# A change to a kernel

A Trainium2 kernel in Tile. Each change is traced through the code before it is run; then its result is given, and at the end why.

## The inputs

From the reference program:

~~~python
D_MODEL = 1024
BATCH = 1
SEQ = 256
DEPTH = 1
CHUNK = 64
N_META = 16
BLOCK = math.gcd(N_META, CHUNK)
N_MIXERS = 2
N_LAYERS_A = (DEPTH + N_MIXERS - 1) // N_MIXERS
N_LAYERS_B = DEPTH // N_MIXERS
EPS = 1e-6
D_FF = 2816
A_HEADS = 8
A_DK = D_MODEL // 2 // A_HEADS
A_DV = D_MODEL // A_HEADS
A_CONV = 4
A_QK = A_HEADS * A_DK
A_V = A_HEADS * A_DV
A_COLS = 2 * A_QK + 2 * A_V + 2 * A_HEADS
B_HEADS = 8
B_DK = 128
B_DV = D_MODEL // B_HEADS
B_F = B_HEADS * B_DK
B_I = B_HEADS * B_DV
B_COLS = 2 * B_F + 2 * B_I
DEPTH_2 = 2
N_A_LAYERS = DEPTH_2 // 2
N_B_LAYERS = DEPTH_2 - N_A_LAYERS
NEG_INF = -1e30
GDN_QK_HEADS = 8
GDN_V_HEADS = 16
GDN_HEAD_DIM = 128
GDN_QK_DIM = GDN_QK_HEADS * GDN_HEAD_DIM
GDN_V_DIM = GDN_V_HEADS * GDN_HEAD_DIM
GDN_CONV_DIM = 2 * GDN_QK_DIM + GDN_V_DIM
GDN_IN_DIM = GDN_CONV_DIM + GDN_V_DIM + 2 * GDN_V_HEADS
GDN_CONV_WIDTH = 4
GDN_CHUNK = 64
SWA_Q_HEADS = 16
SWA_KV_HEADS = 4
SWA_GROUP = SWA_Q_HEADS // SWA_KV_HEADS
SWA_WINDOW = 128
def setup_inputs(seed=0):
    out = dict(first_inputs(seed))
    for name, value in second_inputs(seed + 1).items():
        if name != "x":
            out[name + "_2"] = value
    return out
def setup_inputs(seed=0):
    import zlib
    import numpy as np
    out = dict(_drawn_inputs(seed))
    spreads = {}
    factors = {'a_conv_b': 3.451,
     'a_norm_w_2': 4.205,
     'a_out_norm_w_2': 6.774,
     'kv_norm_w_2': 8.0,
     'b_norm_w_2': 8.0,
     'b_sinks_2': 197.091,
     'ffn_norm_w_2': 4.184,
     'ffn_conv_b_2': 4.063,
     'final_norm_w_2': 22.533,
     'rel_bias_table_2': 3.201}
    for name, (base, spread) in spreads.items():
        noise = np.random.default_rng([zlib.crc32(name.encode()), seed]).standard_normal(out[name].shape)
        drawn = base * np.exp(spread * noise) if base else spread * noise
        out[name] = jnp.asarray(drawn.astype(out[name].dtype))
    for name, factor in factors.items():
        out[name] = (out[name] * factor).astype(out[name].dtype)
    return out
~~~

## The kernel

This version passes the check below. Parts that the changes do not touch are left out, as marked.

~~~python
import math
from contextlib import ExitStack, contextmanager
import numpy as np
import concourse.bass as bass
import concourse.tile as tile
from concourse import mybir
from concourse._compat import with_exitstack
F32 = mybir.dt.float32
F32R = mybir.dt.float32r
I32 = mybir.dt.int32
AF = mybir.ActivationFunctionType
ALU = mybir.AluOpType
AX = mybir.AxisListType
PSUM = bass.MemoryType.PSUM
DRAM = bass.MemoryType.DRAM
D = 1024
KD = 8
NM = 16
SEQ = 256
TT = NM + SEQ
KF = 22
EPS = 1e-6
NEG = -1e30
G_COL = 0
AC_W = 96
AC_B = AC_W + 32
GC_W = AC_B + 8
FC_W = GC_W + 128
FC_B = FC_W + 2 * 132
# ... lines 30 to 38 stand in the diff
NKC = 512
class Weave:
    def __init__(self, pe, dve):
        self.pe, self.fill_dve = pe, dve
        self.now = self.dve = self.block = self.pool = 0.0
        self.done, self.fillers, self.chains, self.active, self.delayed = set(), [], [], [], []
        self.free = [0.0] * 8
    def mark(self, *name):
        self.done.add(name)
    def work(self, d, after=0.0):
        self.dve = max(self.dve, self.now + after) + d
        return self.dve
    def later(self, gen, t):
        self.delayed.append([t, gen])
    def gate(self, depth):
        while self.now < self.free[-depth]:
            yield self.free[-depth]
    def step(self):
        while self.fillers:
            try:
                r = next(self.fillers[0])
            except StopIteration:
                self.fillers.pop(0)
                return True
            self.block = 1e9
            if r is None:
                self.now += self.pe
                self.work(self.fill_dve)
                return True
            if isinstance(r, float):
                self.block = r
# ... lines 70 to 72 left out
    def advance(self, c, pool):
        try:
            cost, lat, d = next(c[1])
            self.now += cost
            c[0] = (self.work(d) if d else self.now) + lat
        except StopIteration:
            pool.remove(c)
    def need(self, name):
        while name not in self.done:
            ready = [c for c in self.delayed if c[0] <= self.now]
            if ready:
                self.advance(ready[0], self.delayed)
            elif not self.step():
                self.now = min([c[0] for c in self.delayed] + [self.block])
    def run(self, conc):
        while self.chains or self.active or self.delayed or self.fillers:
            for c in list(self.chains):
                if len(self.active) < conc and all(d in self.done for d in c[0]):
                    self.active.append([self.now, c[1]])
                    self.chains.remove(c)
            pick = None
            for pool in (self.delayed, self.active):
                for c in pool:
                    if pick is None and c[0] <= self.now:
                        pick = (c, pool)
            if pick is not None:
                self.advance(*pick)
            elif not self.step():
                self.now = min([c[0] for c in self.delayed + self.active] + [self.block])
@with_exitstack
def stack_kernel(ctx, tc, w, xt, cols, rows, gw, baw, rel, kc, kb, out):
    nc = tc.nc
    V, S, P_, T_ = nc.vector, nc.scalar, nc.gpsimd, nc.tensor
    const = ctx.enter_context(tc.tile_pool(name="const", bufs=1))
    wraw = ctx.enter_context(tc.tile_pool(name="wraw", bufs=4))
    wspl = ctx.enter_context(tc.tile_pool(name="wspl", bufs=5))
    act_p = ctx.enter_context(tc.tile_pool(name="act", bufs=1))
    wk = ctx.enter_context(tc.tile_pool(name="wk", bufs=2))
    sm = ctx.enter_context(tc.tile_pool(name="sm", bufs=2))
    pp = ctx.enter_context(tc.tile_pool(name="pp", bufs=1, space=PSUM))
    rot = [0]
    def ps_mm(tag=None):
        if tag is None:
            rot[0] += 1
            tag = "st" if rot[0] % 3 == 0 else "mm"
        return pp.tile([128, 512], F32, name=tag, tag=tag, bufs=2 if tag == "st" else 4)
    def ps_ax():
        return pp.tile([128, 512], F32, name="ax", tag="ax", bufs=2)
    def after(first, then):
# ... lines 122 to 127 stand in the diff
    whole = {}
    def in_extra(u):
        return state["extra"] is not None and u < state["end"] and u % 8 in (1, 4, 7)
    def load_half(u, raw=None):
        if raw is None:
            raw = whole.get(u)
            if raw is None:
                raw = wraw.tile([128, 1024], F32, name="raw", tag="raw")
            lastw[0] = nc.sync.dma_start(out=raw, in_=w[u // 2, :, (u % 2) * 1024:(u % 2) * 1024 + 1024])
        if u in whole:
            state["half"][u] = (raw, None, None)
            return
        pool = state["extra"] if in_extra(u) else wspl
        hi = pool.tile([128, 1024], F32R, name="whi", tag="whi")
        lo = pool.tile([128, 1024], F32R, name="wlo", tag="wlo")
        for c in ((0, 512), (512, 1024)):
            S.copy(hi[:, c[0]:c[1]], raw[:, c[0]:c[1]])
        for c in ((0, 512), (512, 1024)) if u == 0 else ((0, 1024),):
            V.tensor_tensor(out=lo[:, c[0]:c[1]], in0=raw[:, c[0]:c[1]], in1=hi[:, c[0]:c[1]].bitcast(F32),
                            op=ALU.subtract)
        state["half"][u] = (hi, lo, pool)
    @contextmanager
    def more_weights(first, tiles):
        with tc.tile_pool(name="wx", bufs=3) as pool:
            state["extra"], state["end"] = pool, (first + tiles) // 8
            yield
            state["extra"] = None
    def ahead(cur, want):
        while state["next"] < NH and state["next"] <= want:
            u = state["next"]
            extra = in_extra(u)
            live = [v for v in range(cur, u) if state["half"][v][2] is (state["extra"] if extra else wspl)]
# ... lines 160 to 163 left out
    def wtile(base, i):
        t = base + i
        hf = t // 8
        u = hf
# ... lines 168 to 171 left out
        ahead(hf, u)
        hi, lo, _ = state["half"][hf]
        c = (t % 8) * 128
        return hi[:, c:c + 128], None if lo is None else lo[:, c:c + 128]
# ... lines 176 to 188 left out
    for u in range(1, 4):
        raws.append(wraw.tile([128, 1024], F32, name="raw", tag="raw"))
# ... lines 191 to 211 left out
    def mm3(ps, wt, x, first, last):
        hi, lo = wt
        xhh, xll = x
        T_.matmul(ps, hi, xhh, start=first, stop=False)
        T_.matmul(ps, hi, xll, start=False, stop=False)
        lastmm[0] = T_.matmul(ps, lo, xhh, start=False, stop=last)
# ... lines 218 to 222 left out
    def proj(base, nm, kt, rhs, T, evac, group=0, mid=None, pss=None):
        m = 0
        if group:
# ... lines 226 to 235 left out
            if mid is not None:
# ... lines 237 to 255 left out
    def warm(ps, n, dep=None):
        for _ in range(n):
            ins = T_.matmul(ps[:, 0:128], ones, ones, start=True, stop=True)
            if dep is not None:
                after(dep, ins)
    class Norm:
# ... lines 262 to 266 left out
        def add(self, src, warm=True):
            a = self.acc[:, :self.T]
            if self.pe is not None:
# ... lines 270 to 277 left out
            else:
# ... lines 279 to 282 left out
                else:
                    self.last = sq
# ... lines 285 to 288 left out
        def finish(self, half=False, act=True, fill=(0, 0)):
# ... lines 290 to 296 left out
            if pa is None:
                pa = ps_ax()
                for src in (self.acc, self.last):
                    for i, o in enumerate(offs):
                        ins = T_.matmul(pa[:, i:i + 1], src[:, o:o + 128], ones[:, 0:1],
                                        start=src is self.acc and i == 0, stop=src is self.last and i == n - 1)
                if fill[0]:
                    warm(pw, fill[0], ins)
# ... lines 305 to 314 left out
            for i, o in enumerate(offs):
                wd = NM if (T == TT and i == 0) else 128
                ins = T_.transpose(pb[:, o:o + wd], rt[:wd, i:i + 1].to_broadcast([wd, 128]), ident[:wd, :wd])
            if fill[1]:
                warm(pw, fill[1], ins)
# ... lines 320 to 344 left out
    def down(base, kt, rhs, T, t0, post, fin, group=0, pss=None):
        if post is None:
# ... lines 347 to 365 left out
    def ffn(base, T, t0, rb, conv, post, fin, group=4, gi=None):
        with tc.tile_pool(name="hid", bufs=1) as hp, more_weights(base, 66 * KD):
# ... lines 368 to 370 left out
            def evac(m, ps):
# ... lines 372 to 375 left out
                if conv is None:
# ... lines 377 to 397 left out
            proj(base, 2 * KF, KD, xrhs(t0), T, evac, group=group, mid=None if gi is None else lambda: rescale(gi, t0, rb))
# ... lines 399 to 411 left out
    nc.gpsimd.dma_start(out=rowt, in_=bass.AP(tensor=rows.tensor, offset=rows.offset, ap=[[0, 128], [1, 64]]))
# ... lines 413 to 425 left out
    def lnsig(x, n, pool, dep=None):
# ... lines 427 to 429 left out
        ins = S.activation(out=e, in_=a, func=AF.Exp, scale=-1.0)
        if dep is not None:
            after(dep, ins)
# ... lines 433 to 448 left out
    with tc.tile_pool(name="ml", bufs=1) as mp, tc.tile_pool(name="mw", bufs=2) as mq, more_weights(base, 32 * KD):
# ... lines 450 to 545 left out
        def exp_after(ins):
            after(lastsilu[0], ins)
# ... lines 548 to 616 left out
            num(i)
            if i % 2 == 0:
                ogp(4 + i // 2)
                if i < 6:
                    sc(i // 2 + 1)
            if i:
                fin_head(i - 1)
        fin_head(7)
        base += 24 * KD
        down(base, 8, lambda k: (hh[:, k, :], hl[:, k, :]), SEQ, NM, (3, False), fin, group=4)
        base += 8 * KD
    _, rb = n2.finish()
    gdr = ctx.enter_context(tc.tile_pool(name="gdr", bufs=1, space=DRAM))
    UG = 4 * 129 * 32
    ud = [gdr.tile([16, UG], F32, name=f"ud{i}") for i in range(2)]
    xyd = [gdr.tile([64, 32, 64], F32, name=f"xyd{i}") for i in range(2)]
    n3 = []
    gv = ctx.enter_context(ExitStack())
    gvp = gv.enter_context(tc.tile_pool(name="gv", bufs=1))
    gx_ = gvp.tile([128, 4096], F32, name="gx", tag="Vn")
    xg = gx_[:, 0:2048].rearrange("p (k t) -> p k t", k=KD)
    u0 = base // 8 + 66
    whole.update({u0: gx_[:, 2048:3072], u0 + 1: gx_[:, 3072:4096], u0 + 2: None, u0 + 3: None})
    def fin(m):
        S.activation(out=xg[:, m, :], in_=h[:, m, NM:], func=AF.Identity, scale=gcol(6, m))
        if m == 0:
            n3.append(Norm(SEQ, True))
        n3[0].add(h[:, m, NM:])
    ffn(base, SEQ, NM, rb, None, (5, True), fin)
    base += 66 * KD
    _, rb = n3[0].finish()
# ... lines 648 to 656 stand in the diff
        pss = ps_mm("mm")
        qT, kT = {}, {}
        def conv4(c, ps, scaled=True):
            if not scaled:
                zr = wk.tile([128, TT], F32, name="zr", tag="sq", bufs=3)[:, :SEQ]
                V.tensor_tensor(out=zr, in0=ps, in1=rb[:, :SEQ], op=ALU.mult)
                ps = zr
            wc = lambda tap: colt[:, GC_W + tap * 32 + c:GC_W + tap * 32 + c + 1]
            y = wk.tile([128, TT], F32, name="gy", tag="fu0", bufs=3)[:, :SEQ]
            S.activation(out=y, in_=ps, func=AF.Copy, scale=wc(3))
            for d in (1, 2, 3):
                V.scalar_tensor_tensor(out=y[:, d:], in0=ps[:, :SEQ - d], scalar=wc(3 - d), in1=y[:, d:],
# ... lines 669 to 675 stand in the diff
                return ps_mm()
            nfill[0] += 1
            return ps_mm("st") if nfill[0] % 3 else ps_ax()
        tanh0 = [None]
        def tanh_silu(dst, y):
            t = wk.tile([128, TT], F32, name="vs", tag="fu1", bufs=2)[:, :SEQ]
            tanh0[0] = S.activation(out=t, in_=y, func=AF.Tanh, scale=0.5)
            V.scalar_tensor_tensor(out=dst, in0=t, scalar=1.0, in1=y, op0=ALU.add, op1=ALU.mult)
        def ev_qk(m, ps):
            y = conv4((m + 8) % 16, ps, m >= 4)
# ... lines 686 to 694 stand in the diff
            yield 0.0, 1.0, 0.0
            for i in range(2):
                T_.matmul(pss[:, i * 16 + m:i * 16 + m + 1], sq[:, i * 128:i * 128 + 128], ones[:, 0:1],
                          start=True, stop=True)
            fill.mark("q", m)
            yield 0.43, 0.0, 0.0
        def qkp(m):
            late = ("g",) in fill.done
            yield from fill.gate(3)
            ps = ps_fill(late)[:, :SEQ]
            b0 = base + pos["kq"[m // 8], m % 8] * KD
            for k in range(KD):
                mm3(ps, wtile(b0, k), xrhs(NM)(k), k == 0, k == KD - 1)
                yield
            ev_qk(m, ps)
        def vp(m):
            late = ("g",) in fill.done
            yield from fill.gate(3)
            ps = ps_fill(late)[:, :SEQ]
            b0 = base + pos["v", m] * KD
            for k in range(KD):
                mm3(ps, wtile(b0, k), xrhs(NM)(k), k == 0, k == KD - 1)
# ... lines 717 to 725 stand in the diff
            pt = ps_ax()
            for i in range(2):
                T_.transpose(pt[:, i * 128:i * 128 + 128], y[:, i * 128:i * 128 + 128], ident)
            for i in range(2):
                S.activation(out=Vn[:, i, m, :], in_=pt[:, i * 128:i * 128 + 128], func=AF.Copy,
                             scale=nkh[:, i, m // 2:m // 2 + 1])
            fill.mark("v", m)
            yield 0.43, 0.0, 0.0
        bar = gp.tile([32, SEQ], F32, name="bar")
        bab = gp.tile([128, 2, 32], F32, name="bab")
        def first():
            pss4 = [ps_mm()[:, :SEQ] for _ in range(4)]
            for k in range(KD):
                for j in range(4):
                    t = 4 * k + j
                    T_.matmul(pss4[j], wtile(base, t)[0], xg[:, k, :], start=k == 0, stop=k == KD - 1)
            psb = ps_ax()
            for k in range(KD):
                T_.matmul(psb[:32, :SEQ], bat[:, 32 * k:32 * k + 32], xg[:, k, :], start=k == 0, stop=k == KD - 1)
            V.tensor_tensor(out=bar, in0=psb[:32, :SEQ], in1=rb[:32, :SEQ], op=ALU.mult)
            rescale(6, NM, rb)
            for j in range(4):
                ev_qk(j, pss4[j])
        def gates():
            yield 0.0, 0.8, 0.0
            pbt = ps_ax()
            for i in range(2):
                T_.transpose(pbt[:, i * 32:i * 32 + 32], bar[:, i * 128:i * 128 + 128], ident[:32, :32])
            V.tensor_copy(bab, pbt[:, 0:64].rearrange("p (a b) -> p a b", a=2))
            yield 0.2, 0.3, 0.2
            fill.mark("b")
        ssk = gp.tile([128, 2, 8], F32, name="ssk")
        nq2 = gp.tile([128, 2, 8], F32, name="nq2")
        nk = gp.tile([128, 2, 8], F32, name="nk")
        nkh = gp.tile([128, 2, 8], F32, name="nkh")
        rk2 = gp.tile([128, 2, 8], F32, name="rk2")
        ax_ = gp.tile([128, 2, 16], F32, name="ax_")
        ea = gp.tile([128, 16], F32, name="ea")
        gg = gp.tile([128, 2, 16], F32, name="gg")
        bt = gp.tile([128, 2, 16], F32, name="bt")
        cc = gp.tile([128, 2, 16], F32, name="cc")
        cn = gp.tile([128, 2, 16], F32, name="cn")
        gc = gp.tile([128, 2, 16], F32, name="gc")
        gx = gp.tile([128, 16], F32, name="gx")
        def norms():
            psv = pss[:, 0:32].rearrange("p (a b) -> p a b", a=2)
            V.tensor_scalar(out=ssk, in0=psv[:, :, 0:8], scalar1=4.0 * EPS, scalar2=None, op0=ALU.add)
            sskf = ssk.rearrange("p a b -> p (a b)")
            rk = rsqrt_dve(sskf, 16, gp)
            V.tensor_tensor(out=nk.rearrange("p a b -> p (a b)"), in0=sskf, in1=rk, op=ALU.mult)
            V.tensor_scalar(out=nkh, in0=nk, scalar1=0.5, scalar2=None, op0=ALU.mult)
            V.reciprocal(rk2.rearrange("p a b -> p (a b)"), sskf)
            fill.mark("n")
            yield 0.0, 0.0, 2.4
        def norms_q():
            psv = pss[:, 0:32].rearrange("p (a b) -> p a b", a=2)
            V.tensor_scalar(out=nq2, in0=psv[:, :, 8:16], scalar1=4.0 * EPS, scalar2=4.0 * 128.0 * EPS,
                            op0=ALU.add, op1=ALU.mult)
            yield 0.0, 0.0, 0.1
            fill.mark("nq")
        def gates2():
            V.tensor_tensor(out=ax_, in0=bab[:, :, 16:32],
                            in1=rowt[:, 16:32].unsqueeze(1).to_broadcast([128, 2, 16]), op=ALU.add)
            axf = ax_.rearrange("p a b -> p (a b)")
            lg = lnsig(axf, 32, gp)
            V.tensor_scalar(out=axf, in0=axf, scalar1=0.0, scalar2=None, op0=ALU.max)
            V.scalar_tensor_tensor(out=axf, in0=lg, scalar=2.0, in1=axf, op0=ALU.mult, op1=ALU.add)
            after(tanh0[0], S.activation(out=ea, in_=rowt[:, 32:48], func=AF.Exp))
            V.scalar_tensor_tensor(out=gg, in0=ax_, scalar=-1.0, in1=ea.unsqueeze(1).to_broadcast([128, 2, 16]),
                                   op0=ALU.mult, op1=ALU.mult)
            S.activation(out=bt, in_=bab[:, :, 0:16], func=AF.Exp, scale=-1.0)
            btf = bt.rearrange("p a b -> p (a b)")
            V.tensor_scalar(out=btf, in0=btf, scalar1=1.0, scalar2=None, op0=ALU.add)
            V.reciprocal(btf, btf)
            for i in range(2):
                V.tensor_tensor(out=cc[:, i, :].rearrange("p (a b) -> p a b", b=2),
# ... lines 802 to 808 stand in the diff
            T_.matmul(pgc[:, 32:48], ones, gg[:, 0, :], start=True, stop=True)
            V.tensor_copy(gc, pgc[:, 0:32].rearrange("p (a b) -> p a b", a=2))
            V.tensor_tensor(out=gx, in0=pgc[:, 32:48], in1=gc[:, 0, :], op=ALU.subtract)
            yield 0.3, 0.3, 0.2
            fill.mark("g")
        N21, A, zs, hhs, hls = {}, {}, {}, {}, {}
        def urows(g):
            t = ud[g // 16]
            return bass.AP(tensor=t.tensor, offset=t.offset + (g % 16) * UG, ap=[[128, 128], [UG, 2], [1, 128]])
        def zp(m):
            yield from fill.gate(3)
            ps = ps_fill(True)[:, :SEQ]
            b0 = base + pos["z", m] * KD
            for k in range(KD):
                mm3(ps, wtile(b0, k), xrhs(NM)(k), k == 0, k == KD - 1)
                yield
            t = wk.tile([128, TT], F32, name="zt", tag="fu1", bufs=2)[:, :SEQ]
            S.activation(out=t, in_=ps, func=AF.Tanh, scale=0.5)
# ... lines 827 to 833 stand in the diff
            pk = ps_mm("mm")
            T_.matmul(pk[:, 0:256], kt[:, 0:128], kt, start=True, stop=True)
            T_.matmul(pk[:, 256:384], kt[:, 128:256], kt[:, 128:256], start=True, stop=True)
            pq = ps_mm("mm")
            T_.matmul(pq[:, 0:256], kt[:, 0:128], qt, start=True, stop=True)
            T_.matmul(pq[:, 256:384], kt[:, 128:256], qt[:, 128:256], start=True, stop=True)
            pqm = gq.tile([128, 2, 128], F32, name="pqm", tag="pqm", bufs=1)
            V.tensor_tensor(out=pqm, in0=pq[:, 0:384].rearrange("p (a b) -> p a b", a=3)[:, 0:3:2, :],
                            in1=tri.unsqueeze(1).to_broadcast([128, 2, 128]), op=ALU.mult)
            U, A[q8], N21[q8] = [unit(), unit()], [unit(), unit(), unit()], unit()
            pgs = ps_mm("mm")
            for j in range(2):
                vh = 2 * q8 + j
                pg = pgs[:, j * 256:j * 256 + 256]
                for i in range(2):
                    T_.transpose(pg[:, i * 128:i * 128 + 128], gc[:, i, vh:vh + 1].to_broadcast([128, 128]), ident)
                dc = gq.tile([128, 384], F32, name="dc", tag="dc", bufs=2)
                for i in range(2):
                    S.activation(out=dc[:, i * 256:i * 256 + 128], in_=pg[:, i * 128:i * 128 + 128], func=AF.Relu,
                                 scale=-1.0, bias=gc[:, i, vh:vh + 1])
                S.activation(out=dc[:, 128:256], in_=pg[:, 128:256], func=AF.Exp, bias=gx[:, vh:vh + 1])
                dv = dc.rearrange("p (a b) -> p a b", a=3)[:, 0:3:2, :]
                S.activation(out=dv, in_=dv, func=AF.Exp, scale=-1.0)
                for i in range(2):
                    V.scalar_tensor_tensor(out=U[j][:, i * 128:i * 128 + 128], in0=pk[:, i * 256:i * 256 + 128],
                                           scalar=cn[:, i, vh:vh + 1], in1=dc[:, i * 256:i * 256 + 128],
                                           op0=ALU.mult, op1=ALU.mult)
                t = fill.work(0.8)
                fill.later(ustore(q8, j, U[j]), t + 0.5)
                V.tensor_tensor(out=N21[q8][:, j * 128:j * 128 + 128], in0=pk[:, 128:256], in1=dc[:, 128:256],
                                op=ALU.mult)
# ... lines 865 to 878 stand in the diff
                while ("q", 8 + q8) not in fill.done:
                    yield 0.0, 0.5, 0.0
                yield from stage1(q8)
            fill.mark("f", hf)
        B = gp.tile([128, 32, 32], F32, name="B", tag="B")
        Z = gp.tile([128, 32, 32, 2], F32, name="Z", tag="Z")
        P_.memset(Z, 0.0)
        P_.memset(Z.rearrange("p a b t -> p (a b t)")[:, 0:2048:66], 1.0)
        tmp = gp.tile([128, 256], F32, name="tmp")
        lastinv = [None]
# ... lines 889 to 900 stand in the diff
                t = tmp[pr, 0:n * (i + 1)].rearrange("p (r j) -> p r j", r=n)
                ins = P_.tensor_tensor(out=t, in0=X[:, i, 0:i + 1].unsqueeze(1).to_broadcast([64, n, i + 1]),
                                 in1=B[pr, i, i + 1:32].unsqueeze(2).to_broadcast([64, n, i + 1]), op=ALU.mult)
                if first is None and lastinv[0] is not None:
                    after(lastinv[0], ins)
                first = ins
# ... lines 907 to 914 stand in the diff
            u = [unit(), unit()]
            for j in range(2):
                nc.sync.dma_start(out=u[j], in_=urows(4 * q8 + 2 * j))
            t = max(fill.now, turn[0])
            turn[0] = t + 5.0
            yield 0.0, t - fill.now, 0.0
            if q8 < 6:
                XY = xyt[q8 % 3]
            elif q8 == 6:
                XY = gp.tile([128, 4, 256], F32, name="XY", tag="B")
                P_.memset(XY, 0.0)
            else:
                XY = gp.tile([128, 2048], F32, name="XY", tag="Z")[:, 0:1024].rearrange("p (g c) -> p g c", g=4)
# ... lines 928 to 937 stand in the diff
            def us(g, r0, nr, c0, ncl):
                return u[g // 2][r0:r0 + nr, (g % 2) * 128 + c0:(g % 2) * 128 + c0 + ncl]
            r32 = unit()[:, 0:128].rearrange("p (g n) -> p g n", g=4)
            pr = ps_mm("mm")
            for b in (0, 64):
                for g in range(4):
                    ins = T_.matmul(pr[b + 32:b + 64, g * 32:g * 32 + 32], us(g, b, 32, b + 32, 32), X[b:b + 32, g, b:b + 32],
                                    start=True, stop=True)
                    if b == 0 and g == 0:
                        after(lastmm[0], ins)
            for b in (32, 96):
                S.copy(r32[b:b + 32], pr[b:b + 32, 0:128].rearrange("p (g n) -> p g n", g=4))
            yield 0.5, 0.9, 0.0
            px = ps_mm("mm")
            for b in (0, 64):
                for g in range(4):
                    T_.matmul(px[b:b + 32, g * 32:g * 32 + 32], r32[b + 32:b + 64, g, :],
                              Y[b + 32:b + 64, g, b + 32:b + 64], start=True, stop=True)
                for g in range(4 if b == 0 else 0):
                    T_.matmul(px[b + 32:b + 64, g * 32:g * 32 + 32], Y[b + 32:b + 64, g, b + 32:b + 64],
                              r32[b + 32:b + 64, g, :], start=True, stop=True)
            for b in (0, 64):
# ... lines 960 to 966 stand in the diff
                T_.matmul(pr[64:128, g * 64:g * 64 + 64], us(g, 0, 64, 64, 64), X[0:64, g, 0:64], start=True, stop=True)
            S.copy(r64[64:128], pr[64:128, 0:256].rearrange("p (g n) -> p g n", g=4))
            yield 0.43, 0.7, 0.0
            px = ps_mm("mm")
# ... lines 971 to 977 stand in the diff
            pcs = [unit(), unit()]
            pc = [pcs[g // 2][:, (g % 2) * 128:(g % 2) * 128 + 128] for g in range(4)]
            fill.need(("v", 2 * q8))
            fill.need(("v", 2 * q8 + 1))
            pw = ps_mm("mm")
            for j in range(2):
                vh = 2 * q8 + j
                T_.matmul(pw[:, j * 128:j * 128 + 128], Y[:, 2 * j], Vn[:, 0, vh, :], start=True, stop=True)
                S.activation(out=pc[2 * j], in_=pw[:, j * 128:j * 128 + 128], func=AF.Copy,
                             scale=cc[:, 0, vh:vh + 1])
            yield 0.43, 1.0, 0.0
            pw2 = ps_mm("mm")
            for j in range(2):
                T_.matmul(pw2[:, j * 128:j * 128 + 128], n21[:, j * 128:j * 128 + 128], pc[2 * j],
# ... lines 992 to 998 stand in the diff
                T_.matmul(pw3[:, j * 128:j * 128 + 128], Y[:, 2 * j + 1], Vn[:, 1, vh, :], start=True, stop=True)
                S.activation(out=pc[2 * j + 1], in_=pw3[:, j * 128:j * 128 + 128], func=AF.Copy,
                             scale=cc[:, 1, vh:vh + 1])
            yield 0.43, 1.0, 0.0
            yield from outp(q8, pc)
        def outp(q8, pc):
            aa = A.pop(q8)
            po = ps_mm("mm")
            ss = sm.tile([128, 4], F32, name="ss", tag="ss")
            for j in range(2):
                o0 = j * 256
                T_.matmul(po[:, o0:o0 + 128], aa[j][:, 0:128], pc[2 * j], start=True, stop=True)
                T_.matmul(po[:, o0 + 128:o0 + 256], aa[2][:, j * 128:j * 128 + 128], pc[2 * j], start=True, stop=False)
                T_.matmul(po[:, o0 + 128:o0 + 256], aa[j][:, 128:256], pc[2 * j + 1],
                          start=False, stop=True)
            obs = [unit(), unit()]
            ob = [obs[g // 2][:, (g % 2) * 128:(g % 2) * 128 + 128] for g in range(4)]
            for g in range(4):
                S.activation(out=ob[g], in_=po[:, g * 128:g * 128 + 128], func=AF.Square,
                             accum_out=ss[:, g:g + 1])
            rv = sm.tile([128, 4], F32, name="rv", tag="rv")
            V.scalar_tensor_tensor(out=rv.rearrange("p (j i) -> p j i", j=2),
                                   in0=ss.rearrange("p (j i) -> p j i", j=2), scalar=4.0 / 128.0,
                                   in1=nq2[:, :, q8].unsqueeze(1).to_broadcast([128, 2, 2]),
                                   op0=ALU.mult, op1=ALU.add)
# ... lines 1024 to 1030 stand in the diff
            for j in range(2):
                vh = 2 * q8 + j
                fill.need(("z", vh))
                y = gq.tile([128, 256], F32, name="gyo", tag="gyo", bufs=1)
                V.scalar_tensor_tensor(out=y, in0=pt[:, j * 256:j * 256 + 256], scalar=colt[:, WO_C:WO_C + 1],
# ... lines 1036 to 1042 stand in the diff
            while any(("v", m) not in fill.done for m in range(16)):
                yield ("v",)
            acc = [ps_mm("st"), ps_mm("st"), ps_ax(), ps_ax()]
            pss = [acc[j // 2][:, (j % 2) * SEQ:(j % 2) * SEQ + SEQ] for j in range(KD)]
            for k in range(16):
                while ("h", k // 2) not in fill.done:
                    yield ("h", k // 2)
                for j in range(KD):
                    mm3(pss[j], wtile(base_o, KD * k + j), (hhs[k], hls[k]), k == 0 and j % 2 == 0, k == 15 and j % 2 == 1)
                    yield
            for j in range(KD):
                ev_o(j, pss[j])
        def ev_o(m, ps):
# ... lines 1056 to 1061 stand in the diff
        fill.chains = [([("q", 4)], gates()), ([("q", m) for m in range(8)], norms()),
                       ([("q", m) for m in range(8, 16)], norms_q()), ([("n",), ("b",)], gates2()),
                       ([("g",)], front(0)), ([("s", 0)], invert(0)), ([("f", 0)], front(1)),
                       ([("s", 1), ("s", 0)], invert(1))]
        for q8 in range(8):
            cond = [("i", q8 // 4)]
            if 3 <= q8 < 6:
# ... lines 1069 to 1074 stand in the diff
    n5 = Norm(SEQ)
    def fin(m):
        prep(m, 7, NM)
        n5.add(h[:, m, NM:])
    bctx = ctx.enter_context(ExitStack())
    bp = bctx.enter_context(tc.tile_pool(name="bias", bufs=1))
    relt = bp.tile([32, 16], F32, name="relt")
    kbt = bp.tile([33, 384], F32, name="kbt")
    msk = bp.tile([16, 384], F32, name="msk")
    bv = bp.tile([16, 384], F32, name="bv")
    Tb = bp.tile([128, 16, 256], F32, name="Tb")
    bvd = gdr.tile([16, 16, 384], F32, name="bvd")
    def bias_in():
        nc.gpsimd.dma_start(out=relt, in_=rel)
        nc.gpsimd.dma_start(out=kbt, in_=kb)
        nc.gpsimd.dma_start(out=msk, in_=bass.AP(tensor=kb.tensor, offset=kb.offset + 32 * 384, ap=[[0, 16], [1, 384]]))
    def bias_rows():
        pb = ps_ax()
        T_.matmul(pb[:16, 0:384], relt, kbt[:32, :], start=True, stop=True)
        V.tensor_tensor(out=bv, in0=pb[:16, 0:384], in1=msk, op=ALU.add)
        nc.gpsimd.dma_start(out=bvd.rearrange("q h x -> h q x"), in_=bv.unsqueeze(1).to_broadcast([16, 16, 384]))
    pace = bp.tile([128, 16], F32, name="pace")
    def bias_tile(a):
        P_.tensor_copy(pace[:, a:a + 1], newest[0].bitcast(F32))
        nc.gpsimd.dma_start(out=Tb[8 * a:8 * a + 8], in_=bass.AP(
            tensor=bvd.tensor, offset=bvd.offset + (a % 2) * 8 * (16 * 384 - 1) + 127 - 16 * (a // 2), ap=[[16 * 384 - 1, 8], [384, 16], [1, 256]]))
    background[:] = [bias_in, lambda: None, bias_rows, lambda: None]
    for a in range(16):
        background += [lambda a=a: bias_tile(a)]
    ffn(base, SEQ, NM, rb, 0, None, fin, gi=9)
    base += 66 * KD
# ... lines 1106 to 1110 left out
    with more_weights(base, 20 * KD), tc.tile_pool(name="at", bufs=1) as ap_, tc.tile_pool(name="aw", bufs=2) as aq:
        kk = ap_.tile([128, 2, SEQ], F32, name="kk")
        vt = ap_.tile([128, 2, 256], F32, name="vt")
        hh = ap_.tile([128, 8, SEQ], F32R, name="ahh")
        hl = ap_.tile([128, 8, SEQ], F32R, name="ahl")
        def ev_kv(m, ps):
            if m < 2:
                V.tensor_tensor(out=kk[:, m, :], in0=ps, in1=rb[:, :SEQ], op=ALU.mult)
            else:
# ... lines 1120 to 1124 left out
                for i in range(2):
                    S.activation(out=vt[:, i, (m - 2) * 128:(m - 2) * 128 + 128], in_=pt[:, i * 128:i * 128 + 128],
                                 func=AF.Copy, scale=rt[:, i:i + 1])
        proj(base, 4, KD, xrhs(NM), SEQ, ev_kv, group=4)
# ... lines 1129 to 1137 left out
        def hq_of(m, hf):
            return (m if m < 4 else m + 4) + 4 * hf
        def sco(m):
# ... lines 1141 to 1144 left out
            for c0, c1, i, n in ((0, 128, 0, 128), (128, 384, 1, 256)):
                for hf in range(2):
                    pr = slice(64 * hf, 64 * hf + 64)
                    T_.matmul(pq[hf][:, c0:c1], qt[pr, 128 * i:128 * i + 128], kk[pr, (h0 + 4 * hf) // 8, 0:n],
                              start=True, stop=True)
            for hf in range(2):
                hq, ps_ = h0 + 4 * hf, pq[hf]
# ... lines 1152 to 1156 left out
                V.reduce_max(out=mx[:, hf, 0:1], in_=s[:, 0:128], axis=AX.X)
                V.reduce_max(out=mx[:, hf, 1:2], in_=s[:, 128:384], axis=AX.X)
                ss.append(s)
# ... lines 1160 to 1162 left out
            for hf in range(2):
                hq = h0 + 4 * hf
                sk = rowt[:, 48 + hq:49 + hq]
                s = ss[hf]
                V.tensor_scalar(out=nm[:, hf, :], in0=mx[:, hf, :], scalar1=sk, scalar2=-1.0,
                                op0=ALU.max, op1=ALU.mult)
                S.activation(out=s[:, 0:128], in_=s[:, 0:128], func=AF.Exp, bias=nm[:, hf, 0:1],
                             accum_out=dn[:, hf, 0:1])
                S.activation(out=s[:, 128:384], in_=s[:, 128:384], func=AF.Exp, bias=nm[:, hf, 1:2],
                             accum_out=dn[:, hf, 1:2])
                S.activation(out=es[:, hf, :], in_=nm[:, hf, :], func=AF.Exp, bias=sk)
# ... lines 1174 to 1176 left out
        def pv(m):
            ss, dn = pts.pop(m)
            pTs = []
            for hf in range(2):
                pt = ps_ax()
                for i in range(3):
                    T_.transpose(pt[:, i * 128:i * 128 + 128], ss[hf][:, i * 128:i * 128 + 128], ident)
                pT = aq.tile([128, 384], F32, name="pT", tag="pT", bufs=3)
                S.copy(pT, pt[:, 0:384])
                pTs.append(pT)
            po = ps_mm("mm" if m >= 6 else None)
            for hf in range(2):
                kv = hq_of(m, hf) // 4
                v0 = vt[:, 0, kv * 64:kv * 64 + 64]
                v1 = vt[:, 1, kv * 64:kv * 64 + 64]
                pT = pTs[hf]
                o0 = hf * 64
# ... lines 1194 to 1249 left out
def layout(inputs):
# ... lines 1251 to 1263 left out
    parts += [_tiles(gi[:, :6144], [dict(k=8, q=0, v=16, z=32)[kind] + m for kind, m in GD_ORDER], 4),
# ... lines 1265 to 1304 left out
def kernel(**inputs):
# ... lines 1306 to 1310 left out
    for n, a in arrs.items():
        arrays[f"in_{n}"] = a
        args[n] = nc.dram_tensor(f"in_{n}", a.shape, mybir.dt.from_np(a.dtype), kind="ExternalInput").ap()
    out = nc.dram_tensor("out_t", (128, 8, SEQ), F32, kind="ExternalOutput").ap()
# ... lines 1315 to 1320 left out
~~~

## The check

Each version is built for the chip and then run in the instruction-level simulator with its race detector on. The run must end, and the outputs must be finite and agree with the reference within bounds. A version can fail by a data race, a semaphore race, a deadlock, NaN or inf, wrong values, a read of memory that it has not written, or a refusal by the build. The simulator fills memory that was never written with NaN and refuses most reads of bytes that still belong to an earlier tile. Tile gives a tile its slot at its first write; tiles of one tag take their slots in the order in which the code first writes them, while other ready work may be reordered; a deadlock over slots is found when the kernel is built.

## Change 1, to the kernel above

~~~diff
--- before.py
+++ after.py
@@ -30,9 +30,9 @@
 WO_C = FC_B + 88
 NCOL = WO_C + 1
 LOOK = 3
-INVERT_COST = 55.0
-GD_ORDER = [(kind, m) for kind, a, b in (("k", 0, 8), ("q", 0, 4), ("z", 0, 8), ("q", 4, 8), ("z", 8, 16), ("v", 0, 16))
-            for m in range(a, b)]
+INVERT_COST = 51.0
+GD_ORDER = [(kind, m) for kind, a, b in (("k", 0, 8), ("q", 0, 4), ("z", 0, 8), ("q", 4, 8)) for m in range(a, b)]
+GD_ORDER += [km for m in range(8) for km in (("v", m), ("z", 8 + m))] + [("v", m) for m in range(8, 16)]
 K_ID = 0
 K_TRI = 128
 K_ML = 256
@@ -122,6 +122,17 @@
         tc.add_manual_dep(then.ins, first.ins.name,
                           mybir.DependencyInfo(mybir.DependencyClass.NoSync, mybir.DependencyReason.DATA),
                           reason="order")
+    class InOrder:
+        last = None
+        def keep(self, ins):
+            if self.last is not None:
+                after(self.last, ins)
+            self.last = ins
+            return ins
+        def matmul(self, *a, **k):
+            return self.keep(nc.tensor.matmul(*a, **k))
+        def transpose(self, *a, **k):
+            return self.keep(nc.tensor.transpose(*a, **k))
     lastw, lastmm = [None], [None]
     state = {"next": 0, "half": {}, "extra": None, "end": 0}
     NH = 2 * w.shape[0]
@@ -648,9 +659,9 @@
     n4 = Norm(SEQ)
     with tc.tile_pool(name="gd", bufs=1) as gp, tc.tile_pool(name="gw", bufs=2) as gq:
         def unit():
-            return gp.tile([128, SEQ], F32, name="u1k", tag="u1k", bufs=55)
+            return gp.tile([128, SEQ], F32, name="u1k", tag="u1k", bufs=56)
         def unit_r():
-            return gp.tile([128, SEQ], F32R, name="u1k", tag="u1k", bufs=55)
+            return gp.tile([128, SEQ], F32R, name="u1k", tag="u1k", bufs=56)
         Vn = gvp.tile([128, 2, 16, 128], F32, name="Vn", tag="Vn")
         bat = unit()
         nc.gpsimd.dma_start(out=bat, in_=baw.rearrange("p a b -> p (a b)"))
@@ -669,7 +680,7 @@
                                        op0=ALU.mult, op1=ALU.add)
             return y
         pos = {km: i for i, km in enumerate(GD_ORDER)}
-        fill = Weave(pe=0.32, dve=0.14)
+        fill = Weave(pe=0.355, dve=0.155)
         nfill = [0]
         def ps_fill(late):
             if not late:
@@ -686,9 +697,9 @@
             dst = unit()
             (kT if m < 8 else qT)[m % 8] = dst
             tanh_silu(dst, y)
-            t = fill.work(1.2 if m >= 4 else 1.55)
+            t = fill.work(1.43 if m >= 4 else 1.85)
             fill.free.append(t)
-            fill.later(sumsq(m, dst), fill.work(0.34, t + 0.6 - fill.now) + 0.3)
+            fill.later(sumsq(m, dst), fill.work(0.47, t + 0.6 - fill.now) + 0.3)
         def sumsq(m, src):
             sq = wk.tile([128, TT], F32, name="sq", tag="sq", bufs=3)
             S.activation(out=sq[:, :SEQ], in_=src, func=AF.Square)
@@ -717,9 +728,9 @@
                 yield
             y = conv4(16 + m, ps)
             tanh_silu(y, y)
-            t = fill.work(1.2)
+            t = fill.work(1.43)
             fill.free.append(t)
-            fill.later(vt(m, y), fill.work(0.34, t + 0.6 - fill.now) + 0.3)
+            fill.later(vt(m, y), fill.work(0.47, t + 0.6 - fill.now) + 0.4)
         def vt(m, y):
             while ("n",) not in fill.done:
                 yield 0.0, 0.5, 0.0
@@ -802,7 +813,7 @@
                                 in0=bt[:, i, :].rearrange("p (a b) -> p a b", b=2),
                                 in1=rk2[:, i, :].unsqueeze(2).to_broadcast([128, 8, 2]), op=ALU.mult)
             V.tensor_scalar(out=cn, in0=cc, scalar1=-1.0, scalar2=None, op0=ALU.mult)
-            yield 0.0, 1.5, 3.6
+            yield 0.0, 1.5, 5.0
             pgc = ps_ax()
             for i in range(2):
                 T_.matmul(pgc[:, i * 16:i * 16 + 16], tri, gg[:, i, :], start=True, stop=True)
@@ -827,7 +838,7 @@
             z = unit()
             V.scalar_tensor_tensor(out=z, in0=t, scalar=1.0, in1=ps, op0=ALU.add, op1=ALU.mult)
             zs[m] = z
-            fill.free.append(fill.work(0.34, 0.7))
+            fill.free.append(fill.work(0.42, 0.7))
             fill.mark("z", m)
         def stage1(q8):
             kt, qt = kT.pop(q8), qT.pop(q8)
@@ -865,14 +876,20 @@
                 V.tensor_tensor(out=A[q8][2][:, j * 128:j * 128 + 128], in0=pq[:, 128:256], in1=dc[:, 128:256],
                                 op=ALU.mult)
                 V.tensor_tensor(out=A[q8][j].rearrange("p (a b) -> p a b", a=2), in0=pqm, in1=dv, op=ALU.mult)
-                fill.work(1.1)
+                fill.work(1.17)
                 yield 0.86, 0.3, 0.0
         stored = [0]
         def ustore(q8, j, u):
             (nc.gpsimd if q8 < 4 else nc.scalar).dma_start(out=urows(4 * q8 + 2 * j), in_=u)
             stored[0] += 1
+            if stored[0] % 4 == 0 and stored[0] <= 8:
+                bload(stored[0] // 4 - 1)
             if stored[0] % 8 == 0:
                 fill.mark("s", stored[0] // 8 - 1)
+                yield 0.0, 4.0, 0.0
+                if stored[0] == 16:
+                    bload(2)
+                    bload(3)
             yield 0.0, 0.0, 0.0
         def front(hf):
             for q8 in range(4 * hf, 4 * hf + 4):
@@ -889,12 +906,15 @@
         xyt = [gp.tile([128, 4, 256], F32, name=f"XY{i}") for i in range(3)]
         for t in xyt:
             P_.memset(t, 0.0)
+        def bload(q):
+            pr = slice(32 * q, 32 * q + 32)
+            (nc.gpsimd if q < 2 else nc.scalar).dma_start(out=B[pr], in_=bass.AP(
+                tensor=ud[q // 2].tensor, offset=ud[q // 2].offset + 32 * (q % 2) * 129 * 32,
+                ap=[[129 * 32, 32], [128, 32], [1, 32]]))
         def invert(hf):
             p0 = 64 * hf
             pr = slice(p0, p0 + 64)
             X, Y = Z[pr, :, :, 0], Z[pr, :, :, 1]
-            nc.gpsimd.dma_start(out=B[pr], in_=bass.AP(tensor=ud[hf].tensor, offset=ud[hf].offset,
-                                                     ap=[[129 * 32, 64], [128, 32], [1, 32]]))
             first = None
             for i in range(31):
                 n = 31 - i
@@ -907,8 +927,8 @@
                 P_.tensor_tensor(out=X[:, i + 1:32, 0:i + 1], in0=X[:, i + 1:32, 0:i + 1], in1=t, op=ALU.add)
             lastinv[0] = P_.tensor_copy(Y, X.rearrange("p i j -> p j i"))
             nc.gpsimd.dma_start(out=xyd[hf], in_=Z[pr].rearrange("p a b t -> p a (b t)"))
-            fill.pool = max(fill.pool, fill.now + 6.0) + INVERT_COST
-            yield 0.0, fill.pool + 6.0 - fill.now, 0.0
+            fill.pool = max(fill.pool + 3.0, fill.now + 8.0) + INVERT_COST
+            yield 0.0, fill.pool + 8.0 - fill.now, 0.0
             fill.mark("i", hf)
         turn = [0.0]
         def levels(q8):
@@ -928,10 +948,11 @@
                 P_.memset(XY, 0.0)
             src = xyd[q8 // 4]
             for a in range(4):
-                ins = nc.sync.dma_start(out=XY[32 * a:32 * a + 32, :, 64 * a:64 * a + 64], in_=bass.AP(
+                ins = nc.scalar.dma_start(out=XY[32 * a:32 * a + 32, :, 64 * a:64 * a + 64], in_=bass.AP(
                     tensor=src.tensor, offset=src.offset + (16 * (q8 % 4) + a) * 2048,
                     ap=[[64, 32], [4 * 2048, 4], [1, 64]]))
                 after(lastw[0], ins)
+                after(lastmm[0], ins)
             xyv = XY.rearrange("p g (c t) -> p g c t", t=2)
             X, Y = xyv[:, :, :, 0], xyv[:, :, :, 1]
             yield 0.0, 3.0, 0.0
@@ -960,7 +981,7 @@
                 V.tensor_copy(Y[b:b + 32, :, b + 32:b + 64], px[b:b + 32, 0:128].rearrange("p (g n) -> p g n", g=4))
                 if b == 0:
                     V.tensor_copy(X[32:64, :, 0:32], px[32:64, 0:128].rearrange("p (g n) -> p g n", g=4))
-            yield 1.0, 0.4, 0.8
+            yield 0.9, 0.5, 0.9
             r64 = unit().rearrange("p (g n) -> p g n", g=4)
             pr = ps_mm("mm")
             for g in range(4):
@@ -971,7 +992,7 @@
             for g in range(4):
                 T_.matmul(px[0:64, g * 64:g * 64 + 64], r64[64:128, g, :], Y[64:128, g, 64:128], start=True, stop=True)
             V.tensor_copy(Y[0:64, :, 64:128], px[0:64, 0:256].rearrange("p (g n) -> p g n", g=4))
-            yield 0.43, 0.4, 0.3
+            yield 0.43, 0.5, 0.42
             yield from solve(q8, Y)
         def solve(q8, Y):
             n21 = N21.pop(q8)
@@ -992,7 +1013,7 @@
                           start=True, stop=True)
             V.tensor_tensor(out=Vn[:, 1, 2 * q8:2 * q8 + 2, :], in0=Vn[:, 1, 2 * q8:2 * q8 + 2, :],
                             in1=pw2[:, 0:256].rearrange("p (a b) -> p a b", a=2), op=ALU.subtract)
-            yield 0.43, 0.4, 0.34
+            yield 0.47, 0.5, 0.42
             pw3 = ps_mm("mm")
             for j in range(2):
                 vh = 2 * q8 + j
@@ -1024,7 +1045,7 @@
             ro = rsqrt_dve(rv, 4, sm)
             for g in range(4):
                 S.activation(out=ob[g], in_=po[:, g * 128:g * 128 + 128], func=AF.Copy, scale=ro[:, g:g + 1])
-            yield 1.28, 2.7, 1.2
+            yield 1.34, 4.2, 2.6
             pt = ps_mm("mm")
             for g in range(4):
                 T_.transpose(pt[:, g * 128:g * 128 + 128], ob[g], ident)
@@ -1036,7 +1057,7 @@
                                        in1=zs.pop(vh), op0=ALU.mult, op1=ALU.mult)
                 hhs[vh], hls[vh] = unit_r(), unit_r()
                 split(hhs[vh], hls[vh], y)
-            yield 0.85, 0.8, 1.5
+            yield 0.45, 1.0, 1.8
             fill.mark("h", q8)
         base_o = base + 48 * KD
         def op_all():
@@ -1056,6 +1077,7 @@
             V.tensor_tensor(out=h[:, m, NM:], in0=ps, in1=h[:, m, NM:], op=ALU.add)
             prep(m, 9, NM)
             n4.add(h[:, m, NM:])
+        T_ = InOrder()
         first()
         gen = {"k": qkp, "q": lambda m: qkp(8 + m), "v": vp, "z": zp}
         fill.fillers = [gen[kind](m) for kind, m in GD_ORDER[4:]] + [op_all()]
@@ -1069,6 +1091,7 @@
                 cond.append(("h", q8 - 3))
             fill.chains.append((cond, levels(q8)))
         fill.run(6)
+        T_ = nc.tensor
         base += 64 * KD
     gv.close()
     _, rb = n4.finish()
~~~

### Trace

1. The hunks, in order.
- INVERT_COST goes from 55 to 51, and GD_ORDER interleaves v0..7 with z8..15. `layout` and `pos` both read GD_ORDER.
- InOrder wraps `nc.tensor.matmul` and `nc.tensor.transpose` with a NoSync edge from the previous PE instruction.
- Tag u1k goes from 55 to 56 slots of [128, 256] F32.
- Weave pe/dve and many work/yield constants change. They alter the order in which code is emitted.
- `ustore` gains `bload` calls and a 4.0 yield. `invert` loses its DMA into `B[pr]`. `bload(q)` writes `B[32q:32q+32]` from `ud[q//2]`.
- fill.pool arithmetic changes.
- The XY loads in `levels` move from sync to scalar and gain an edge from `lastmm[0]`.
- `T_ = InOrder()` is set before `first()` and reset after `fill.run(6)`.

2. GD_ORDER. The first part gives k0..7, q0..3, z0..7, q4..7, which is 24 entries. Eight (v, z) pairs add 16, and v8..15 add 8, for 48 in all. `base_o = base + 48 * KD` still fits. `layout` builds the weights from the same list, and the fillers run `GD_ORDER[4:]` in the same order, so `wtile` is still called in rising order. The first four entries are k0..3, as `first()` expects. No kind is lost or doubled.

3. InOrder. Does the rebinding reach the nested functions? `T_` is a local of `stack_kernel`, assigned there and again there, so closures such as `mm3` see the new object. Only `matmul` and `transpose` are called on it in the printed lines, and both return the instruction, so `lastmm[0]` and the `ins` values stay valid. Every edge runs from an earlier emitted instruction to a later one, so these edges alone close no cycle.

4. u1k slots. When all stage1 calls are done, A holds 8*3 = 24 and N21 holds 8, making 32. zs adds at most 16, giving 48. When ("i", 0) is marked, levels 0, 1 and 2 each take two `u` tiles at their start: 54. Level 0 takes r32 (55). r32 is dead after the px matmuls, and r64 takes the count to 55 again. After that u0 is dead (52 with r64 dead), pcs bring 54, N21 drops to 53, and obs bring 55. One r32 or r64 of the next level gives 56. This just fits, and in the new order some z tiles come later, which lowers it. The exact interleaving depends on the weave; no excess is shown.

5. `bload` addresses. UG = 4*129*32 = 16512. A diagonal block b of matrix g lies at g*16512 + b*4128, so partition 4g+b has stride 129*32 = 4128, as the AP states. 32 partitions cover 8 matrices, and each `ustore` writes two, so four stores fill one quarter. At stored = 4, `bload(0)` reads matrices 0..7; at 8, `bload(1)` reads 8..15 at offset 32*4128. For q = 2, 3 the tensor is `ud[1]`. Shapes are 32 x 32 x 32 on both sides, inside the tile. The addresses are right.

6. Order of `bload` against the reader. `invert(hf)` no longer writes B. Its first reader is `in1=B[pr, i, i + 1:32]`, with pr = 0:64 or 64:128. Who writes those bytes before it?

For hf = 0: the chain waits on ("s", 0). At the eighth store the code runs `bload(stored[0] // 4 - 1)`, which is `bload(1)`, and only then `fill.mark("s", ...)`. `bload(0)` came at the fourth store. So B[0:64] is written in emission order before `invert(0)` is emitted.

For hf = 1: stored = 12 fails `stored[0] <= 8`, so nothing is loaded, and stored = 16 fails it too. At 16 the code runs `fill.mark("s", 1)`, then `yield 0.0, 4.0, 0.0`, and only on resumption `bload(2)` and `bload(3)`. The mark precedes the loads.

7. Does the weave emit `invert(1)` inside that gap? `advance` sets the `ustore` entry to c[0] = now + 4.0. The next trip of `run` visits the chains: `([("s", 1), ("s", 0)], invert(1))` has both names done and becomes active with time `now`, provided fewer than 6 chains are active. Active then are at most `invert(0)`, sleeping until about 67 us after s0 (8 + 51 + 8), `front(1)`, perhaps `norms_q`, and none of the levels while i0 is unmarked. The limit is not met.

The pick takes a delayed entry only if `c[0] <= self.now`; the `ustore` entry is 4.0 ahead. `invert(1)` is ready at once. Ahead of it can stand only a ready `vt` step, costing 0.43, or steps that cost nothing. The fillers come only `elif` nothing is picked, so they do not move time first. Four microseconds of picks in front of it would need about nine ready `vt` entries, and they arrive at least about 2.84 us apart (8 steps of 0.355).

Could i0 come before s1, so that the store runs inside `need`? Between s0 and s1 lie the q4..7 fillers, behind z0..7: at most twelve items of about 2.84 us, some 34 us, plus four stage1 calls. That is within 67 us. Even later, `run` would start the chain on its next trip, unless `need` itself ran on past the 4.0.

8. Consequence. `invert(1)` runs to its first yield in one `next`, so all 31 multiplies and the store into `xyd[1]` are emitted before `bload(2)`. Tile takes dependencies from emission order, so the later loads are held behind these reads as a write after read. Nothing orders them the other way. B has its slot from `bload(0)`, but partitions 64..127 have no write before `P_.tensor_tensor(... in1=B[pr, ...])` with pr = 64:128. The bytes are either those of an earlier pool's tile, which the simulator refuses, or NaN fill. `gp` opens after the pools of the `ffn` calls have closed, so earlier tiles' bytes are likely there. No memset of B appears in the printed lines.

9. Other places. The XY loads on the ACT queue write SBUF from `xyd`, and the matmuls and copies that use XY depend on them through Tile. The Trainium skill's DMA page says a dependent DMA needs the completion semaphore of the earlier one; Tile supplies that for the DRAM tile `xyd`, whose DMA is emitted in `invert` before `fill.mark("i", hf)`. The edge from `lastmm[0]` points forward. For q8 = 6 the tag "B" tile is written after mark i1, by which time `bload(2)` and `bload(3)` have been emitted, so the slot order stays consistent. No fault is added here.

10. Weighing. The slot count is tight but shows no deadlock. The read of B[64:128] before its load follows from the emission order itself and holds on practically every schedule. The simulator is expected to stop at the first multiply of `invert(1)` on a read of bytes not written by this tile.

Verdict before the run: it reads memory that it has not written, or goes out of bounds (chance of passing: 6 in 100).

### Result

The version read memory that it had not written, or went out of bounds.

~~~text
RuntimeError: Attempt to read data for sbuf tensor B_6819 (id: 836) accessed memory that's potentially conflicting with
  - wlo_6423 (line 153, id: 768)
~~~

## Trying a fix

Steps 6 to 8 found it: `B_6819` is `B`, whose partitions 64 to 127 still hold bytes of `wlo_6423` when `invert(1)` reads them. The repair emits `bload(2)` and `bload(3)` before `("s", 1)` is marked, the sole gate on that chain for these loads.

~~~diff
--- before.py
+++ after.py
@@ -886,9 +886,9 @@
                 bload(stored[0] // 4 - 1)
             if stored[0] % 8 == 0:
-                fill.mark("s", stored[0] // 8 - 1)
-                yield 0.0, 4.0, 0.0
                 if stored[0] == 16:
+                    yield 0.0, 4.0, 0.0
                     bload(2)
                     bload(3)
+                fill.mark("s", stored[0] // 8 - 1)
             yield 0.0, 0.0, 0.0
         def front(hf):
~~~

With the mark after both loads, `invert(1)` is emitted later than every write of `B[64:128]`, and Tile makes its multiplies wait for them. The mark of `("s", 0)` keeps its place. The second chain starts 4.0 later, but `fill.pool + 3.0` probably still sets when `("i", 1)` falls, so the count of `u1k` tiles hardly moves. That count, tight at 56 slots, is the main remaining risk, since the patch shifts the order in which tiles are written. Chance of passing: 84 in 100.

The patched version passed the check.

The run confirms the order of loads and mark, and that 56 `u1k` slots suffice; on a chip the patched version was not run. The patch cures the fault. It gives up the 4.0 pause after the eighth store, which no load followed, and the head start of `invert(1)`. The message gives no partitions: "partitions 64 to 127" in the cause is read from the code.

## Why change 1 failed

Tile orders accesses by emission, so loads emitted after the reads wait for them instead of feeding them. The rule comes from the code: a mark announces data only if the writes are emitted before it, or after it with no `yield` between.

In the kernel before the change, `invert` itself emitted the DMA into `B[pr]` ahead of the first multiply, which protected it.

On a chip the code would invert leftover weight bytes for matrices 16 to 31, so the harm is real (not run).

The trace in hindsight. The trace's forecast was right. Steps 6 to 8 decided it, and the message bears out step 8's reading that an earlier pool's bytes lie there; its alternative of NaN falls away.

The 67 (8 + 51 + 8) and 34 (12 × 2.84) of step 7 recount correctly, as do the 16512 and 4128 of step 5.

Step 4's slot count left the weave's interleaving open; that the version reached the simulator settles that doubt, since a deadlock over slots is found when the kernel is built. No second fault showed.

To carry over. When a load is moved out of its consumer into a generator that marks completion, check that every load is emitted before the mark the consumer waits for, or, if one comes after the mark, that no `yield` lies between the two.
